# A change to a kernel

A Trainium2 kernel in raw Bass. Each change is traced through the code before it is run; then its result is given, and at the end why.

## The inputs

From the reference program:

~~~python
D_MODEL = 2048
BATCH = 1
SEQ = 256
DEPTH = 1
GRID_W = 64
CTX_LEN = 256
D_FF = 5632
N_MOD = 9
EPS = 1e-6
HG_WIDTH = D_MODEL // 2
HG_HEADS = 8
HG_DK = HG_WIDTH // HG_HEADS
HG_DV = HG_WIDTH // HG_HEADS
CHUNK = 64
HY_WIDTH = D_MODEL - HG_WIDTH
FILT_EMB = 33
FILT_ORDER = 64
DECAY_TARGET = 1e-2
DECAY_FAST_PCT = 0.3
DECAY_SLOW_PCT = 1.5
COL_Q = 3 * HG_WIDTH
COL_G = 4 * HG_WIDTH
COL_HY = 5 * HG_WIDTH
IN_COLS = 5 * HG_WIDTH + 3 * HY_WIDTH
kernel_name = 'hybrid_hgrn2_hyena_macaron_dit'
F32 = jnp.float32
_drawn_inputs = setup_inputs
def setup_inputs(seed: int = 0) -> dict:
    key = jax.random.key(seed)
    ks = iter(jax.random.split(key, 40))
    def nrm(shape, scale):
        return jax.random.normal(next(ks), shape, F32) * scale
    def gain(shape):
        return 1.0 + nrm(shape, 0.02)
    return {
        'x': nrm((BATCH, SEQ, D_MODEL), 1.0),
        'c': nrm((BATCH, D_MODEL), 1.0),
        'ctx': nrm((BATCH, CTX_LEN, D_MODEL), 1.0),
        'c_ctx': nrm((D_MODEL,), 1.0),
        'ada_w': nrm((DEPTH, D_MODEL, N_MOD * D_MODEL), D_MODEL ** -0.5),
        'ada_b': nrm((DEPTH, N_MOD * D_MODEL), 0.02),
        'norm_ffn1': gain((DEPTH, D_MODEL)),
        'ffn1_w1': nrm((DEPTH, D_MODEL, D_FF), D_MODEL ** -0.5),
        'ffn1_w3': nrm((DEPTH, D_MODEL, D_FF), D_MODEL ** -0.5),
        'ffn1_w2': nrm((DEPTH, D_FF, D_MODEL), D_FF ** -0.5),
        'norm_mix': gain((DEPTH, D_MODEL)),
        'w_in': nrm((DEPTH, D_MODEL, IN_COLS), D_MODEL ** -0.5),
        'hg_lb_logits': nrm((2, DEPTH + 1, HG_WIDTH), 0.5),
        'hg_norm': gain((DEPTH, HG_WIDTH)),
        'hy_conv_w': nrm((DEPTH, 3, 3 * HY_WIDTH), 3 ** -0.5),
        'hy_conv_b': nrm((DEPTH, 3 * HY_WIDTH), 0.02),
        'filt_w1': nrm((DEPTH, FILT_EMB, FILT_ORDER), FILT_EMB ** -0.5),
        'filt_b1': nrm((DEPTH, FILT_ORDER), 0.1),
        'filt_w2': nrm((DEPTH, FILT_ORDER, FILT_ORDER), FILT_ORDER ** -0.5),
        'filt_b2': nrm((DEPTH, FILT_ORDER), 0.1),
        'filt_w3': nrm((DEPTH, FILT_ORDER, FILT_ORDER), FILT_ORDER ** -0.5),
        'filt_b3': nrm((DEPTH, FILT_ORDER), 0.1),
        'filt_freq': 1.0 + nrm((DEPTH, FILT_ORDER), 0.1),
        'filt_w_out': nrm((DEPTH, FILT_ORDER, 4 * HY_WIDTH), FILT_ORDER ** -0.5),
        'hy_d': nrm((DEPTH, 2, HY_WIDTH), 0.1),
        'w_out': nrm((DEPTH, D_MODEL, D_MODEL), D_MODEL ** -0.5),
        'norm_ffn2': gain((DEPTH, D_MODEL)),
        'ffn2_w1': nrm((DEPTH, D_MODEL, D_FF), D_MODEL ** -0.5),
        'ffn2_w3': nrm((DEPTH, D_MODEL, D_FF), D_MODEL ** -0.5),
        'ffn2_w2': nrm((DEPTH, D_FF, D_MODEL), D_FF ** -0.5),
        'final_norm': gain((D_MODEL,)),
    }
def setup_inputs(seed=0):
    import zlib
    import numpy as np
    out = dict(_drawn_inputs(seed))
    spreads = {}
    factors = {'ctx': 3.244,
     'norm_ffn1': 5.679,
     'norm_mix': 4.281,
     'hg_norm': 22.471,
     'hy_conv_b': 64.0,
     'filt_b1': 4.866,
     'filt_b2': 3.637,
     'filt_b3': 4.102,
     'filt_freq': 8.0,
     'norm_ffn2': 22.208,
     'final_norm': 7.88}
    for name, (base, spread) in spreads.items():
        noise = np.random.default_rng([zlib.crc32(name.encode()), seed]).standard_normal(out[name].shape)
        drawn = base * np.exp(spread * noise) if base else spread * noise
        out[name] = __import__('jax').numpy.asarray(drawn.astype(out[name].dtype))
    for name, factor in factors.items():
        out[name] = (out[name] * factor).astype(out[name].dtype)
    return out
~~~

## The kernel

This version passes the check below. Parts that the changes do not touch are left out, as marked.

~~~python
from contextlib import ExitStack
import numpy as np
import concourse.bass as bass
from concourse import mybir
F32 = mybir.dt.float32
F32R = mybir.dt.float32r
I32 = mybir.dt.int32
ACT = mybir.ActivationFunctionType
ALU = mybir.AluOpType
P = 128
D = 2048
KB = D // P
SEQ = 256
CTX = 256
TB = SEQ // P
FF = 5632
CHUNK = 256
N_CHUNK = FF // CHUNK
N_MOD = 9
# ... lines 20 to 27 left out
FILT_ORDER = 64
LEVELS = 8
UNIT = 1024
RING = 4
# ... lines 32 to 34 left out
U_CTX = U_FFN1 + 12 * N_CHUNK
U_HG = U_CTX + 12 * PAIRS
U_HY = U_HG + 20 * PAIRS
U_OUT = U_HY + 12 * PAIRS
# ... lines 39 to 48 stand in the diff
    n2 = 2 * SEQ
    t = np.arange(SEQ, dtype=np.float64)
# ... lines 51 to 82 left out
class Units:
    def __init__(self, base, it=0, per=0):
        self.base, self.it, self.per = base, it, per
    def slot(self, j):
        return j % RING
# ... lines 88 to 92 left out
def build(nc, i, out):
    with ExitStack() as life:
        def sem(name):
            return life.enter_context(nc.semaphore(name))
        def sb(name, shape, dt=F32, scope=life):
            return scope.enter_context(nc.sbuf_tensor(name, shape, dt))
# ... lines 99 to 105 left out
        ones_1 = sb("ones_1", [P, P])
        rows = [sb(f"rows{n}", [P, P]) for n in range(3)]
        cols = [sb(f"cols{n}", [P, P]) for n in range(3)]
        mods = sb("mods", [P, N_MOD, KB, 2])
        silu_c = sb("silu_c", [P, KB, 2])
        scale_a = sb("scale_a", [P, 3, KB, 2])
        gate = sb("gate", [P, 3, KB, 2])
# ... lines 113 to 115 left out
        lbe = sb("lbe", [P, 2, 2, HEADS])
        lbt = sb("lbt", [P, 2, HEADS])
# ... lines 118 to 128 stand in the diff
        first = ExitStack()
        dft = sb("dft", [P, T_COLS], scope=first)
        emb = sb("emb", [FILT_EMB, SEQ], scope=first)
        window = sb("window", [P, TB, HY], scope=first)
        fw1 = sb("fw1", [FILT_EMB, FILT_ORDER], scope=first)
        fw23 = sb("fw23", [FILT_ORDER, 2, FILT_ORDER], scope=first)
        fbias = sb("fbias", [FILT_ORDER, 4], scope=first)
        fout = sb("fout", [FILT_ORDER, 2, 512], scope=first)
        hyd_row = sb("hyd_row", [1, 512], scope=first)
        hid = [sb(f"hid{n}", [FILT_ORDER, SEQ], scope=first) for n in range(3)]
# ... lines 139 to 144 left out
        tabs = sb("tabs", [P, TB, 2, 512], scope=first)
        l1inv = sb("l1inv", [P, 512], scope=first)
        tsum = sb("tsum", [P, TB, 512], scope=first)
        tdif = sb("tdif", [P, TB, 512], scope=first)
# ... lines 149 to 223 left out
        bank = [life.enter_context(nc.psum_tensor(f"bank{n}", [P, 512], F32)) for n in range(8)]
        spec_dram = nc.dram_tensor("spec_spill", [2, P, 6, HY], F32, kind="Internal").ap()
        raw_in = [sem(f"raw_in{s}") for s in range(RING)]
        hi_done = sem("hi_done")
# ... lines 228 to 234 stand in the diff
        y_in = sem("y_in")
        tab_in = sem("tab_in")
# ... lines 237 to 248 left out
        fs_in = sem("fs_in")
        fs_taps_pe = sem("fs_taps_pe")
        fs_taps = sem("fs_taps")
        fs_abs = sem("fs_abs")
        fs_l1 = sem("fs_l1")
        fs_inv = sem("fs_inv")
        fs_norm = sem("fs_norm")
        fs_spec = sem("fs_spec")
        fs_out = sem("fs_out")
        fs_dma = sem("fs_dma")
# ... lines 259 to 262 left out
            return {n: sem(f"{tag}_{n}") for n in ("sq", "sum", "mean", "root", "rstd", "xn", "hi", "lo")}
        n1, nctx, nx, n2, nf = [norm_sems(t) for t in ("n1", "nc", "nx", "n2", "nf")]
        mod_done = sem("mod_done")
        def ffn_sems(tag):
            return {n: sem(f"{tag}_{n}") for n in ("silu", "gmul", "ghi", "glo", "bdone", "bfree")}
        fa, fb_ = ffn_sems("ffn1"), ffn_sems("ffn2")
# ... lines 269 to 275 left out
        ms = chain_sems("wout", ("hi", "lo", "res"))
# ... lines 277 to 283 left out
        def col_src(w, kg, c0):
            return w[kg * 4 * P:(kg + 1) * 4 * P, bass.ds(c0, 256)].rearrange("(k p) c -> p k c", p=P)
# ... lines 286 to 298 left out
        def three_pass(o, slot, c0, hi, lo, start, stop):
            nc.tensor.matmul(o, w_hi[slot][:, c0:c0 + P], hi, start=start, stop=False, skip_group_check=True)
            nc.tensor.matmul(o, w_hi[slot][:, c0:c0 + P], lo, start=False, stop=False, skip_group_check=True)
            return nc.tensor.matmul(o, w_lo[slot][:, c0:c0 + P], hi, start=False, stop=stop, skip_group_check=True)
        def col_unit(pe, un, j, kg, outs2, hi, lo, shared):
            pe.wait_ge(lo_done, un.number(j) + 1)
            for k in range(4):
                kb = 4 * kg + k
                for b in range(2):
                    last = three_pass(outs2[b], un.slot(j), k * 256 + b * P, hi(kb), lo(kb),
                                      kb == 0 and (b == 0 or not shared), kb == KB - 1)
            last.then_inc(w_used, 1)
# ... lines 311 to 323 left out
                    nc.vector.tensor_copy(sq_sum[:, 0:ntok], sq[0][:, 0:ntok]).then_inc(s["sum"], 1)
# ... lines 325 to 333 left out
        def modulate_dve(ve, s, which, src, lo, tcs):
# ... lines 335 to 346 left out
            for kb in range(KB):
# ... lines 348 to 355 left out
                ins.then_inc(s["lo"], 1)
        def modulate_act(ac, s, which, hi, tcs):
            shift = (0, 3, 6)[which]
            for kb in range(KB):
                ac.wait_ge(s["xn"], kb + 1)
                for t in range(len(tcs)):
                    ins = nc.scalar.activation(hi(t, kb), xn[kb % 2][:, t * 256:(t + 1) * 256], ACT.Identity,
                                               bias=mods[:, shift, kb, tcs[t]:tcs[t] + 1])
                ins.then_inc(s["hi"], 1)
        n1["hi_ap"] = lambda t, kb: h1_hi[:, t, kb, :]
# ... lines 366 to 379 stand in the diff
                load_unit(sy, un, j, col_src(w1 if j < 4 else w3, j % 4, 0))
            def body(un, c, ada, it):
                for j in range(12):
                    if j < 8:
# ... lines 384 to 432 stand in the diff
                    else:
                        last.then_inc(w_used, 1)
            un = Units(base)
            for j in range(8):
                up(un, j, None)
            def body(un, c, ada, it):
                for j in range(12):
                    if j < 8:
# ... lines 441 to 450 stand in the diff
                down(un, j, j, N_CHUNK - 1)
        def ffn_act(ac, s, base, sil, g, g_hi, ntok, loops):
            def silu(un, j, c):
                ac.wait_ge(w_used, used(un, j))
# ... lines 455 to 461 stand in the diff
                    nc.scalar.activation(g_hi[b][:], g[b][:], ACT.Copy).then_inc(s["ghi"], 1)
            un = Units(base)
            for j in range(8):
                round_unit(ac, un, j + AHEAD)
                if j == 3:
                    silu(un, j, 0)
            ghi(0)
# ... lines 469 to 474 stand in the diff
                        ac.wait_ge(w_used, used(un, j))
                        ghi(c + 1)
            ffn_loops(ac, base, body, loops)
            un = Units(base + 8 + 12 * (N_CHUNK - 1))
            for j in range(4):
# ... lines 480 to 498 stand in the diff
                        ve.wait_ge(s["bdone"], c * 12 + (3 * jj + q + 1))
                    else:
# ... lines 501 to 507 stand in the diff
            for j in range(8):
                rest_unit(ve, un, j + AHEAD)
            gmul(un, 7, 0)
            glo(0)
            def body(un, c, ada, it):
                for j in range(12):
                    rest_unit(ve, un, j + AHEAD)
                    if j == 7:
# ... lines 516 to 524 stand in the diff
            for j in range(4):
                if un.number(j + AHEAD) < U_END:
                    rest_unit(ve, un, j + AHEAD)
                add(un, j, j, N_CHUNK - 1)
# ... lines 529 to 547 left out
        def _(sy):
# ... lines 549 to 561 left out
            with sy.Fori(0, 2) as filt:
                for half in range(2):
                    sy.wait_ge(fs_taps_pe, filt * 8 + (half * 4 + 4))
                    for r in range(2):
                        sy.dma_start(fout[:, r, :],
                                     i["filt_w_out"][0][:, bass.ds(filt * (2 * HY) + (r * HY + half * 512), 512)]
                                     ).then_inc(fs_in, 16)
# ... lines 569 to 577 stand in the diff
                for j in range(12):
                    load_unit(sy, un, j, col_src(w_in, j % 4, it * 256 + HG_COLS[j // 4]))
            with sy.Fori(0, PAIRS) as it:
# ... lines 581 to 595 left out
            sy.wait_ge(fin["dma"], 16 * TB)
# ... lines 597 to 599 left out
        def _(po):
# ... lines 601 to 606 stand in the diff
                total = cg[:].rearrange("p d h t -> p d (h t)")
                for lv in range(LEVELS):
                    m = 1 << lv
                    if lv:
                        po.wait_ge(cs["sum"], it * 24 + 3 * lv)
                    pair = total.rearrange("p d (n s) -> p d n s", s=2)
                    behind, before = halves(csum[:, 0], m)[:, :, 0, :], halves(csum[:, 1], m)[:, :, 1, :]
                    shape = list(behind.shape)
                    nc.gpsimd.tensor_tensor(behind, behind, pair[:, 0, :, 1:2].to_broadcast(shape), ALU.add
                                            ).then_inc(cs["sum"], 1)
# ... lines 617 to 619 left out
                    nc.gpsimd.tensor_tensor(nxt, pair[:, :, :, 0], pair[:, :, :, 1], ALU.add).then_inc(cs["sum"], 1)
                    total = nxt
# ... lines 622 to 626 left out
            with po.Fori(0, PAIRS) as it:
                po.wait_ge(xs["init"], it + 1)
                po.wait_ge(xs["log"], it * 2 + 2)
                for lv in range(LEVELS):
# ... lines 631 to 635 left out
                    behind, before = halves(xe[:, 0], m), halves(xe[:, 1], m)
# ... lines 637 to 645 left out
            po.wait_ge(xs["mix"], 1 + PAIRS)
            po.dma_start(dfty[:], i["t_dft"]).then_inc(ys["tab"], 16)
            with po.Fori(0, PAIRS) as it:
                po.wait_ge(ys["specfree"], it + 1)
                for f in range(2):
                    po.dma_start(spec[:, f, :, :, :].rearrange("p a b c -> p (a b) c"),
                                 spec_dram[f][:, :, bass.ds(it * 256, 256)]).then_inc(ys["spec"], 16)
        SMALL = 16 * (len(ROWS) + 9)
        @block.tensor
# ... lines 655 to 660 stand in the diff
            for n in range(3):
# ... lines 662 to 664 left out
            for n in range(3):
                if n:
                    pe.wait_ge(fm_sin, n)
                nc.tensor.matmul(bank[0][0:FILT_ORDER, 0:SEQ], fw1[:] if n == 0 else fw23[:, n - 1, :],
                                 emb[:] if n == 0 else hid[n - 1][:], start=True, stop=True).then_inc(fm_pe, 1)
# ... lines 670 to 685 left out
            pe.wait_ge(tab_in, 32)
# ... lines 687 to 713 stand in the diff
                            ins = nc.tensor.matmul(bank[5 if (half * 5 + o) % 2 else 7][:],
# ... lines 715 to 723 stand in the diff
            ffn_pe(pe, fa, U_FFN1, lambda k: h1_hi[:, :, k, :], lambda k: h1_lo[:, :, k, :], g1_hi, g1_lo, 512, F1_LOOPS)
            norm_pe(pe, nctx, 256)
            pe.wait_ge(nctx["lo"], KB)
            with pe.Fori(0, PAIRS) as it:
# ... lines 728 to 791 left out
            with pe.Fori(0, PAIRS) as it:
# ... lines 793 to 797 left out
                for f in range(2):
# ... lines 799 to 816 left out
                    for b in range(2):
                        for n, (ri, fb) in enumerate(((0, 0), (0, 1), (1, 0), (1, 1))):
                            tab = (T_ITR, T_ITI)[ri] + fb * 256
# ... lines 820 to 842 left out
        @block.scalar
# ... lines 844 to 849 stand in the diff
            ac.wait_ge(lb_dve, 3)
            nc.scalar.activation(lbe[:], lbe[:], ACT.Exp).then_inc(lb_act, 1)
            for n in range(3):
                ac.wait_ge(fm_dve, 6 * (n + 1))
                nc.scalar.activation(hid[n][:], ang[n % 2][:], ACT.Sin).then_inc(fm_sin, 1)
            for g in range(16):
                ac.wait_ge(tr_done, g + 1)
                dst = x_res if g < 8 else y_res
                nc.scalar.activation(dst[:, 2 * (g % 8):2 * (g % 8) + 2, :].rearrange("p a c -> p (a c)"),
                                     bank[g % 4][:], ACT.Copy).then_inc(tr_out, 1)
            ac.wait_ge(tr_out, 16)
# ... lines 861 to 868 stand in the diff
                                             ).then_inc(fs_out, 1)
                    ac.wait_ge(fs_out, filt * 10 + (half * 5 + 7))
# ... lines 871 to 882 stand in the diff
                ac.wait_ge(w_used, value)
                nc.scalar.activation(k_ap, bank[b][:], ACT.Sigmoid, scale=-1.0)
                nc.scalar.activation(g_ap, bank[b][:], ACT.Sigmoid).then_inc(s["gate"], 1)
                ac.wait_ge(s["gate"], it * 2 + (d + 1))
                ac.wait_ge(s["cur"], it + 1)
                for h in range(2):
                    ins = nc.scalar.activation(g_ap[:, h * 256:(h + 1) * 256], g_ap[:, h * 256:(h + 1) * 256], ACT.Ln,
                                               scale=cur[:, 4 + 2 * d + h:5 + 2 * d + h], bias=cur[:, 2 * d + h:2 * d + h + 1])
                ins.then_inc(s["log"], 1)
                for h in range(2):
                    ins = nc.scalar.activation(k_ap[:, h * 256:(h + 1) * 256], k_ap[:, h * 256:(h + 1) * 256], ACT.Copy,
                                               scale=cur[:, 4 + 2 * d + h:5 + 2 * d + h])
# ... lines 895 to 956 left out
            with ac.Fori(0, PAIRS) as it:
                un = Units(U_HY, it, 12)
                for j in range(12):
                    round_unit(ac, un, j + AHEAD)
                    if j % 4 == 3:
# ... lines 962 to 964 left out
                        for b in range(2):
                            c0 = p * 8 + b * 4
                            ins = nc.scalar.activation(conv[:, p, b, :], bank[p][:, b * 256:(b + 1) * 256], ACT.Identity,
                                                       scale=y_cur[:, c0 + 1:c0 + 2], bias=y_cur[:, c0 + 3:c0 + 4])
                        ins.then_inc(ys["cb"], 1)
                for f in range(2):
                    ac.wait_ge(ys["tpe"], it * 2 + (f + 1))
                    nc.scalar.activation(flat(ut[:]), bank[3][:], ACT.Copy).then_inc(ys["ut"], 1)
            ac.wait_ge(ys["z"], 2 + 2 * PAIRS)
            for n in range(4):
                nc.scalar.activation(m_hi[:, 4 * n:4 * n + 4, :], mix[:, 4 * n:4 * n + 4, :], ACT.Copy).then_inc(ms["hi"], 1)
# ... lines 976 to 979 left out
            ac.wait_ge(ms["res"], 2 + KB // 2)
# ... lines 981 to 987 stand in the diff
                ac.wait_ge(fin["tr"], g + 1)
                nc.scalar.activation(xt[:, a, q * 512:(q + 1) * 512], bank[g % 4][:], ACT.Copy).then_inc(fin["ev"], 1)
# ... lines 990 to 995 stand in the diff
            ve.sem_inc(xs["pred"], 2)
            ve.sem_inc(ys["z"], 2)
            ve.sem_inc(ys["specfree"], 1)
            ve.sem_inc(ms["res"], 2)
            for n in range(3):
                ve.wait_ge(rows_t, n + 1)
                nc.vector.tensor_copy(cols[n][:, 0:N_COLS[n]], bank[n][:, 0:N_COLS[n]]).then_inc(cols_done, 1)
# ... lines 1003 to 1020 left out
            for part in range(3):
                for w in range(4):
                    c0 = w * 24 + part * 8
                    dst = hy_cols[:, :, part * 8:(part + 1) * 8].rearrange("p a (b w) -> p a b w", w=4)[:, :, :, w]
# ... lines 1025 to 1049 left out
                nc.vector.tensor_scalar(r[:], a[:], PI, -PI, ALU.min, ALU.max).then_inc(fm_dve, 1)
            norm_dve(ve, n1, 512)
# ... lines 1052 to 1069 stand in the diff
                    ve.wait_ge(fs_spec, filt * 10 + (half * 5 + 5))
                    nc.vector.tensor_tensor(tsum[:], taps[:, :, 0, :], taps[:, :, 1, :], ALU.add)
                    nc.vector.tensor_tensor(tdif[:], taps[:, :, 1, :], taps[:, :, 0, :], ALU.subtract).then_inc(fs_inv, 1)
                    ve.wait_ge(fs_inv, filt * 8 + (half * 4 + 2))
                    for a in range(TB):
                        nc.vector.tensor_tensor(tsum[:, a, :], tsum[:, a, :], l1inv[:], ALU.mult)
                        ins = nc.vector.tensor_tensor(tdif[:, a, :], tdif[:, a, :], l1inv[:], ALU.mult)
                        ins.then_inc(fs_inv, 1)
# ... lines 1078 to 1115 stand in the diff
            with ve.Fori(0, PAIRS) as it:
                un = Units(U_CTX, it, 12)
                ve.wait_ge(cs["stout"], it + 1)
                nc.vector.tensor_copy(c_cur[:], hg_cols[:, bass.ds(it, 1), :].rearrange("p a c -> p (a c)")).then_inc(cs["cur"], 1)
# ... lines 1120 to 1261 left out
~~~

## The check

Each version is built for the chip and then run in the instruction-level simulator with its race detector on. The run must end, and the outputs must be finite and agree with the reference within bounds. A version can fail by a data race, a semaphore race, a deadlock, NaN or inf, wrong values, a read of memory that it has not written, or a refusal by the build. The simulator fills memory that was never written with NaN and refuses most reads of bytes that still belong to an earlier tile. The race detector takes semaphore waits and drains, with what follows from them, as order. Queue order serves between TensorE's matmuls and transposes, except in the row-tile case below; on another engine it does not order a compute instruction's write after an earlier compute instruction's read, whatever the distance. It also counts as data races, when nothing orders them, two engines on one PSUM bank and 32-partition quadrant, reads included; two matmuls from different row tiles of one tiling mode into one bank and quadrant; and two Pool instructions in which different Q7 cores both read or both write the same 16 partitions, the cores being counted from each operand's start partition. A wait on an engine's compute instruction covers its earlier compute instructions. Most reads of SBUF or PSUM bytes last written under another tensor's name are refused, padding included.

## Change 1, to the kernel above

~~~diff
--- before.py
+++ after.py
@@ -39,10 +39,14 @@
 U_FFN2 = U_OUT + 4 * (KB // 2)
 U_END = U_FFN2 + 12 * N_CHUNK
 ADA_FIRST = 3
-ADA_LOOPS = 16
-ADA_PER = (N_MOD - ADA_FIRST) * (KB // 2) // ADA_LOOPS
+HALF = 1024
+ADA_FIRST_H = 2 * ADA_FIRST
+ADA_BOTH = 4
+ADA_LATENT = 8
 FILT_STEPS = 4
-ADA_STEP = ADA_FIRST * (KB // 2) // FILT_STEPS
+ADA_BODY = 3 * KB
+ADA_PE = (3, 6, 9, 12, 15)
+ADA_EW = KB - len(ADA_PE)
 T_COS, T_SIN, T_COSN, T_SINN, T_ITR, T_ITI = 0, 512, 1024, 1280, 1792, 2304
 T_COLS = 2816
 def shape_tables():
@@ -118,11 +122,15 @@
         hg_cols = sb("hg_cols", [P, PAIRS, 10])
         hy_cols = sb("hy_cols", [P, PAIRS, 24])
         states = sb("states", [P, PAIRS, 4, DK])
-        sq = [sb(f"sq{s}", [P, 512]) for s in range(2)]
+        ada_sum = [states[:, 2 * t:2 * t + 2].rearrange("p a n c -> p (a n c)") for t in range(2)]
+        sq2 = sb("sq2", [P, 2 * 512])
+        sq = [sq2[:, n * 512:(n + 1) * 512] for n in range(2)]
         sq_sum = sb("sq_sum", [P, 512])
         root = sb("root", [P, 512])
         rstd = sb("rstd", [P, 512])
-        xn = [sb(f"xn{s}", [P, 512]) for s in range(2)]
+        xn2 = sb("xn2", [P, 2 * 512])
+        xn = [xn2[:, n * 512:(n + 1) * 512] for n in range(2)]
+        ada_prod = [sq2, xn2]
         ffn1 = ExitStack()
         y_res = sb("y_res", [P, KB, CTX], scope=ffn1)
         ada_raw = [sb(f"ada_raw{s}", [P, UNIT], scope=ffn1) for s in range(RING)]
@@ -228,7 +236,11 @@
         lo_done = sem("lo_done")
         w_used = sem("w_used")
         ada_in = [sem(f"ada_in{s}") for s in range(RING)]
+        ada_x = sem("ada_x")
+        ada_c = sem("ada_c")
+        ada_add = sem("ada_add")
         ada_used = sem("ada_used")
+        ada_pe = sem("ada_pe")
         ada_out = sem("ada_out")
         small_in = sem("small_in")
         x_in = sem("x_in")
@@ -366,14 +378,15 @@
         nctx["hi_ap"] = lambda t, kb: hc_hi[:, kb, :]
         nx["hi_ap"] = lambda t, kb: hx_hi[:, kb, :]
         n2["hi_ap"] = lambda t, kb: h2_hi[:, kb, :]
-        def ffn_loops(eng, base, body, loops):
+        def ffn_loops(eng, base, body, loops, before=lambda ada: None):
             start = 0
             for count, ada in loops:
+                before(ada)
                 with eng.Fori(0, count) as it:
                     body(Units(base + 8 + 12 * start, it, 12), it + start if start else it, ada, it)
                 start += count
-        F1_LOOPS = ((ADA_LOOPS, True), (N_CHUNK - 1 - ADA_LOOPS, False))
-        F2_LOOPS = ((N_CHUNK - 1, False),)
+        F1_LOOPS = ((ADA_BOTH, 2), (ADA_LATENT, 1), (N_CHUNK - 1 - ADA_BOTH - ADA_LATENT, 0))
+        F2_LOOPS = ((N_CHUNK - 1, 0),)
         def ffn_sync(sy, base, w1, w3, w2, loops):
             un = Units(base)
             for j in range(8):
@@ -384,49 +397,101 @@
                         load_unit(sy, un, j, col_src(w1 if j < 4 else w3, j % 4, (c + 1) * CHUNK))
                     else:
                         load_unit(sy, un, j, row_src(w2, c, j - 8))
-                    if ada:
-                        load_ada(sy, ADA0 + j, it, 12, lambda pair: (it * ADA_PER + (pair + ADA_FIRST * KB // 2)) * 256, j)
-            ffn_loops(sy, base, body, loops)
+                    for m in ada_at(j) if ada else ():
+                        sy.wait_ge(ada_x, c * KB + (RING + ADA_FIRST_H * ADA_EW + m - 3))
+                        if ada == 2:
+                            sy.wait_ge(ada_c, c * KB + (RING + ADA_FIRST_H * ADA_EW + m - 3))
+                        load_ada(sy, m, c + ADA_FIRST_H)
+            def before(ada):
+                if ada == 1:
+                    sy.wait_ge(ada_c, RING + ADA_FIRST_H * ADA_EW + ADA_BOTH * KB)
+            if len(loops) > 1:
+                sy.wait_ge(ada_pe, 1 + ADA_FIRST_H)
+            ffn_loops(sy, base, body, loops, before)
             un = Units(base + 8 + 12 * (N_CHUNK - 1))
             for j in range(4):
                 load_unit(sy, un, j, row_src(w2, N_CHUNK - 1, j))
-        ADA0 = ADA_FIRST * KB // 2 * 4
         ada_w = i["ada_w"][0]
-        def load_ada(sy, n0, it, per, col, j):
-            sy.wait_ge(ada_used, it * per + (n0 + 1))
-            sy.dma_start(ada_raw[j % RING][:].rearrange("p (a c) -> p a c", a=4),
-                         col_src(ada_w, j % 4, col(j // 4))).then_inc(ada_in[j % RING], 16)
-        def ada_unit(pe, n0, it, per, j, to):
-            pe.wait_ge(ada_in[j % RING], (it * (per // RING) + (n0 // RING + 1)) * 16)
-            for k in range(4):
-                kb = 4 * (j % 4) + k
-                for b in range(2):
-                    last = nc.tensor.matmul(bank[to][:, 2 * b:2 * b + 2],
-                                            ada_raw[j % RING][:, k * 256 + b * P:k * 256 + (b + 1) * P],
-                                            silu_c[:, kb, :], start=(kb == 0 and b == 0), stop=(kb == KB - 1),
-                                            skip_group_check=True)
-            last.then_inc(ada_used, 1)
-        mods_flat = mods[:].rearrange("p m k t -> p (m k t)")
-        def ada_take(ve, used_value, pair, to):
-            ve.wait_ge(ada_used, used_value)
-            nc.vector.tensor_copy(mods_flat[:, bass.ds(pair * 4, 4)], bank[to][:, 0:4]).then_inc(ada_out, 1)
+        def ada_at(j):
+            return range(2 * j, 2 * j + 2) if j < 8 else ()
+        def load_ada(sy, m, half):
+            sy.dma_start(ada_raw[m % RING][:], ada_w[m % KB * P:(m % KB + 1) * P, bass.ds(half * HALF, HALF)]
+                         ).then_inc(ada_in[m % RING], 16)
+        def ada_landed(eng, m, first, it, per):
+            eng.wait_ge(ada_in[m % RING], (it * (per // RING) + ((first + m) // RING + 1)) * 16)
+        def ew_before(m):
+            return sum(n % KB not in ADA_PE for n in range(m))
+        def pe_before(m):
+            return m - ew_before(m)
+        def first_slot_free(sy, m, it):
+            last = m - RING
+            wrap = ADA_BODY if last < 0 else 0
+            if (last + wrap) % KB in ADA_PE:
+                value = pe_before(last + wrap + 1) - (pe_before(ADA_BODY) if wrap else 0)
+                sy.wait_ge(ada_used, it * pe_before(ADA_BODY) + (RING + value))
+            else:
+                value = ew_before(last + wrap + 1) - (ew_before(ADA_BODY) if wrap else 0)
+                sy.wait_ge(ada_x, it * ew_before(ADA_BODY) + (RING + value))
+                sy.wait_ge(ada_c, it * ew_before(ADA_BODY) + (RING + value))
+        def first_units(ms):
+            return [m for m in ms if m % KB not in ADA_PE]
+        def ada_vector(ve, m, x_done, half):
+            kb = m % KB
+            if kb == 0:
+                ve.wait_ge(ada_pe, half + 1)
+                nc.vector.tensor_scalar(ada_sum[0], ada_raw[m % RING][:], silu_c[:, kb, 0:1], None, ALU.mult
+                                        ).then_inc(ada_x, 1)
+            else:
+                ve.wait_ge(ada_x, x_done)
+                nc.vector.scalar_tensor_tensor(out=ada_sum[0], in0=ada_raw[m % RING][:], scalar=silu_c[:, kb, 0:1],
+                                               in1=ada_sum[0], op0=ALU.mult, op1=ALU.add).then_inc(ada_x, 1)
+        def ada_scalar(ac, m, n, added, half):
+            kb = m % KB
+            if kb == 0:
+                ac.wait_ge(ada_pe, half + 1)
+                dst = ada_sum[1]
+            else:
+                ac.wait_ge(ada_add, added)
+                dst = ada_prod[n % 2][:]
+            nc.scalar.activation(dst, ada_raw[m % RING][:], ACT.Copy, scale=silu_c[:, kb, 1:2]).then_inc(ada_c, 1)
+        def ada_gpsimd(po, n, c_done, added):
+            po.wait_ge(ada_c, c_done)
+            po.wait_ge(ada_add, added)
+            nc.gpsimd.tensor_tensor(ada_sum[1], ada_sum[1], ada_prod[n % 2][:], ALU.add).then_inc(ada_add, 1)
+        def ada_total(pe, to, streams, fresh):
+            for b in range(HALF // P):
+                for t in range(streams):
+                    ins = nc.tensor.matmul(bank[to][:, 2 * b + t:2 * b + t + 1], ada_sum[t][:, b * P:(b + 1) * P],
+                                           ones_1[:, 0:1], start=fresh and b == 0 and t == 0, stop=True,
+                                           skip_group_check=True)
+            ins.then_inc(ada_pe, 1)
+        mods_flat = mods[:].rearrange("p m k t -> p (m k) t")
+        def ada_take(ve, half, to, streams):
+            ve.wait_ge(ada_pe, half + 2)
+            nc.vector.tensor_copy(mods_flat[:, bass.ds(half * 8, 8), 0:streams],
+                                  bank[to][:, 0:16].rearrange("p (b t) -> p b t", t=2)[:, :, 0:streams]).then_inc(ada_out, 1)
+        DOWN = {512: (4, 5, 6), 256: (4, 5, 6, 7)}
+        def up_bank(b, ntok):
+            return bank[b][:, 0:ntok] if ntok == 512 else bank[b // 2][:, b % 2 * 256:(b % 2 + 1) * 256]
         def ffn_pe(pe, s, base, hi, lo, g_hi, g_lo, ntok, loops):
+            downs = DOWN[ntok]
             def out(b):
-                return bank[b][:, 0:ntok]
+                return up_bank(b, ntok)
             def up(un, j, c):
                 if c is not None and j in (0, 4):
                     pe.wait_ge(s["silu"] if j == 0 else s["gmul"], c * 2 + 2)
                 b0 = 0 if j < 4 else 2
-                col_unit(pe, un, j, j % 4, [out(b0), out(b0 + 1)], hi, lo, False)
+                col_unit(pe, un, j, j % 4, [out(b0), out(b0 + 1)], hi, lo, ntok == 256)
             def down(un, j, jj, c):
                 if jj == 0:
                     pe.wait_ge(s["glo"], c * 2 + 2)
                 pe.wait_ge(lo_done, un.number(j) + 1)
                 for q in range(4):
                     d = 4 * jj + q
-                    pe.wait_ge(s["bfree"], c * KB + (d + 1))
+                    before = d - len(downs) if d >= len(downs) else 15 - (15 - d) % len(downs) - KB
+                    pe.wait_ge(s["bfree"], c * KB + (before + 1 + KB))
                     for f in range(2):
-                        last = three_pass(bank[4 + d % 2][:, 0:ntok], un.slot(j), f * 512 + q * P,
+                        last = three_pass(bank[downs[d % len(downs)]][:, 0:ntok], un.slot(j), f * 512 + q * P,
                                           g_hi[f][:], g_lo[f][:], f == 0, f == 1)
                     if q < 3:
                         last.then_inc(s["bdone"], 1)
@@ -441,10 +506,12 @@
                         up(un, j, c)
                     else:
                         down(un, j, j - 8, c)
-                    if ada:
-                        if j % 4 == 0:
-                            pe.wait_ge(ada_out, it * ADA_PER + (ADA_FIRST * KB // 2 + j // 4 + 1 - (j > 0)))
-                        ada_unit(pe, ADA0 + j, it, 12, j, 6 + j // 4 % 2)
+                    if ada and j == 10:
+                        pe.wait_ge(ada_x, c * KB + (RING + ADA_FIRST_H * ADA_EW + KB))
+                        if ada == 2:
+                            pe.wait_ge(ada_add, c * (KB - 1) + (1 + ADA_FIRST_H * (ADA_EW - 1) + KB - 1))
+                        pe.wait_ge(ada_out, c + (ADA_FIRST_H + 1))
+                        ada_total(pe, 7, ada, True)
             ffn_loops(pe, base, body, loops)
             un = Units(base + 8 + 12 * (N_CHUNK - 1))
             for j in range(4):
@@ -455,7 +522,7 @@
                 for b in range(2):
                     if not (isinstance(c, int) and c == 0):
                         ac.wait_ge(s["gmul"], c * 2 + (b + 1 - 2))
-                    nc.scalar.activation(sil[b][:], bank[b][:, 0:ntok], ACT.Silu).then_inc(s["silu"], 1)
+                    nc.scalar.activation(sil[b][:], up_bank(b, ntok), ACT.Silu).then_inc(s["silu"], 1)
             def ghi(c):
                 for b in range(2):
                     ac.wait_ge(s["gmul"], c * 2 + (b + 1))
@@ -469,6 +536,10 @@
             def body(un, c, ada, it):
                 for j in range(12):
                     round_unit(ac, un, j + AHEAD)
+                    for m in ada_at(j) if ada == 2 else ():
+                        ada_landed(ac, m, ADA_FIRST_H * KB, c, KB)
+                        added = 0 if m <= 1 else m - 2
+                        ada_scalar(ac, m, m - 1, c * (KB - 1) + (1 + ADA_FIRST_H * (ADA_EW - 1) + added), c + ADA_FIRST_H)
                     if j == 3:
                         silu(un, j, c + 1)
                     if j == 11:
@@ -480,19 +551,20 @@
                 if un.number(j + AHEAD) < U_END:
                     round_unit(ac, un, j + AHEAD)
         def ffn_dve(ve, s, base, sil, g, g_hi, g_lo, ntok, res, gt, loops):
-            ve.sem_inc(s["bfree"], 2)
+            ve.sem_inc(s["bfree"], KB)
+            downs = DOWN[ntok]
             def gmul(un, j, c):
                 ve.wait_ge(w_used, used(un, j))
                 for b in range(2):
                     ve.wait_ge(s["silu"], c * 2 + (b + 1))
-                    nc.vector.tensor_tensor(g[b][:], sil[b][:], bank[2 + b][:, 0:ntok], ALU.mult).then_inc(s["gmul"], 1)
+                    nc.vector.tensor_tensor(g[b][:], sil[b][:], up_bank(2 + b, ntok), ALU.mult).then_inc(s["gmul"], 1)
             def glo(c):
                 for b in range(2):
                     ve.wait_ge(s["ghi"], c * 2 + (b + 1))
                     nc.vector.tensor_tensor(g_lo[b][:], g[b][:], g_hi[b][:].bitcast(F32), ALU.subtract).then_inc(s["glo"], 1)
             def add(un, j, jj, c):
                 if jj == 0:
-                    ve.wait_ge(s["bfree"], c * KB + 2)
+                    ve.wait_ge(s["bfree"], c * KB + KB)
                 for q in range(4):
                     d = 4 * jj + q
                     if q < 3:
@@ -501,7 +573,7 @@
                         ve.wait_ge(w_used, used(un, j))
                     for t, part in enumerate(res):
                         ins = nc.vector.scalar_tensor_tensor(
-                            out=part[:, d, :], in0=bank[4 + d % 2][:, t * 256:(t + 1) * 256],
+                            out=part[:, d, :], in0=bank[downs[d % len(downs)]][:, t * 256:(t + 1) * 256],
                             scalar=gate[:, gt, d, t:t + 1], in1=part[:, d, :], op0=ALU.mult, op1=ALU.add)
                     ins.then_inc(s["bfree"], 1)
             un = Units(base)
@@ -516,9 +588,11 @@
                         gmul(un, j, c + 1)
                     if j >= 8:
                         add(un, j, j - 8, c)
-                    if ada and j % 4 == 3:
-                        ada_take(ve, it * 12 + (ADA0 + j + 1 + RING),
-                                 it * ADA_PER + (ADA_FIRST * KB // 2 + j // 4), 6 + j // 4 % 2)
+                    for m in ada_at(j) if ada else ():
+                        ada_landed(ve, m, ADA_FIRST_H * KB, c, KB)
+                        ada_vector(ve, m, c * KB + (RING + ADA_FIRST_H * ADA_EW + m), c + ADA_FIRST_H)
+                if ada:
+                    ada_take(ve, c + ADA_FIRST_H, 7, ada)
                 glo(c + 1)
             ffn_loops(ve, base, body, loops)
             un = Units(base + 8 + 12 * (N_CHUNK - 1))
@@ -569,9 +643,9 @@
                     sy.wait_ge(fs_norm, filt * 2 + (half + 1))
                     sy.dma_start(hyd_row[:], i["hy_d"][0][bass.ds(filt, 1), half * 512:(half + 1) * 512]
                                  ).then_inc(fs_hyd, 16)
-                    for j in range(4 * ADA_STEP):
-                        load_ada(sy, half * 4 * ADA_STEP + j, filt, 8 * ADA_STEP,
-                                 lambda pair: (filt * (2 * ADA_STEP) + (half * ADA_STEP + pair)) * 256, j)
+                    for m in range(24 * half, 24 * half + 24):
+                        first_slot_free(sy, m, filt)
+                        load_ada(sy, m, filt * 3 + m // KB)
             ffn_sync(sy, U_FFN1, i["ffn1_w1"][0], i["ffn1_w3"][0], i["ffn1_w2"][0], F1_LOOPS)
             with sy.Fori(0, PAIRS) as it:
                 un = Units(U_CTX, it, 12)
@@ -601,6 +675,17 @@
             nc.gpsimd.memset(ones_d[:], 1.0 / D).then_inc(memsets, 1)
             nc.gpsimd.memset(ones_h[:], 1.0 / DK).then_inc(memsets, 1)
             nc.gpsimd.memset(ones_1[:], 1.0).then_inc(memsets, 1)
+            po.sem_inc(ada_add, 1)
+            with po.Fori(0, 2) as filt:
+                for m in first_units(range(ADA_BODY)):
+                    if m % KB:
+                        n = ew_before(m) - (m // KB + 1)
+                        ada_gpsimd(po, n, filt * (3 * ADA_EW) + (RING + ew_before(m) + 1),
+                                   filt * (3 * (ADA_EW - 1)) + (1 + n))
+            with po.Fori(0, ADA_BOTH) as it:
+                for m in range(1, KB):
+                    ada_gpsimd(po, m - 1, it * KB + (RING + ADA_FIRST_H * ADA_EW + m + 1),
+                               it * (KB - 1) + (1 + ADA_FIRST_H * (ADA_EW - 1) + m - 1))
             with po.Fori(0, PAIRS) as it:
                 po.wait_ge(cs["log"], it * 2 + 2)
                 po.wait_ge(cs["init"], it + 1)
@@ -655,6 +740,7 @@
         def _(pe):
             pe.sem_inc(w_used, RING)
             pe.sem_inc(ada_used, RING)
+            pe.sem_inc(ada_pe, 1)
             pe.sem_inc(fs_taps_pe, 4)
             pe.sem_inc(fs_spec, 5)
             pe.wait_ge(small_in, SMALL)
@@ -687,27 +773,21 @@
             pe.wait_ge(n1["root"], 1)
             with pe.Fori(0, 2) as filt:
                 for half in range(2):
-                    def ada_pairs(first, count):
-                        for pair in range(first, first + count):
-                            pe.wait_ge(ada_out, filt * (2 * ADA_STEP) + (half * ADA_STEP + pair + 1))
-                            for j in range(4 * pair, 4 * pair + 4):
-                                ada_unit(pe, half * 4 * ADA_STEP + j, filt, 8 * ADA_STEP, j, 6)
-                    ada_pairs(0, 1)
-                    pe.wait_ge(fs_in, filt * 64 + (half * 32 + 32))
-                    pe.wait_ge(fs_taps, filt * 8 + (half * 4 + 4))
-                    for a in range(TB):
-                        for r in range(2):
-                            nc.tensor.matmul(bank[2 * a + r][:], hid[2][:, a * P:(a + 1) * P], fout[:, r, :],
-                                             start=True, stop=True).then_inc(fs_taps_pe, 1)
-                    ada_pairs(1, 2)
-                    pe.wait_ge(fs_abs, filt * 2 + (half + 1))
-                    for n in range(4):
-                        ins = nc.tensor.matmul(bank[4][:], ones_1[:], tabs[:, n // 2, n % 2, :], start=(n == 0), stop=(n == 3))
-                    ins.then_inc(fs_l1, 1)
-                    ada_pairs(3, 1)
-                    pe.wait_ge(fs_norm, filt * 2 + (half + 2))
-                    for o, (tab, part) in enumerate(((T_COS, tsum), (T_COS + P, tsum), (T_SIN, tdif), (T_SIN + P, tdif),
-                                                     (T_COSN, tsum))):
+                    def units(*ms):
+                        for m in ms:
+                            if m % KB == ADA_PE[0]:
+                                pe.wait_ge(ada_out, filt * 3 + (m // KB + 1))
+                            ada_landed(pe, m, 0, filt, ADA_BODY)
+                            for b in range(HALF // P):
+                                ins = nc.tensor.matmul(bank[6][:, 2 * b:2 * b + 2], ada_raw[m % RING][:, b * P:(b + 1) * P],
+                                                       silu_c[:, m % KB, :], start=(m % KB == ADA_PE[0] and b == 0),
+                                                       stop=False, skip_group_check=True)
+                            ins.then_inc(ada_used, 1)
+                    def total(h):
+                        pe.wait_ge(ada_x, filt * (3 * ADA_EW) + (RING + (h + 1) * ADA_EW))
+                        pe.wait_ge(ada_add, filt * (3 * (ADA_EW - 1)) + (1 + (h + 1) * (ADA_EW - 1)))
+                        ada_total(pe, 6, 2, False)
+                    def spectra(o, tab, part):
                         pe.wait_ge(fs_out, filt * 10 + (half * 5 + o + 1))
                         for a in range(TB):
                             step = 256 if tab != T_COSN else P
@@ -715,9 +795,33 @@
                                                    dft[:, tab + a * step:tab + a * step + P], part[:, a, :],
                                                    start=(a == 0), stop=(a == 1))
                         ins.then_inc(fs_spec, 1)
-                        if o == 2:
-                            ada_pairs(4, 1)
-                    ada_pairs(5, 1)
+                    if half:
+                        units(25)
+                    pe.wait_ge(fs_in, filt * 64 + (half * 32 + 32))
+                    pe.wait_ge(fs_taps, filt * 8 + (half * 4 + 4))
+                    for a in range(TB):
+                        for r in range(2):
+                            nc.tensor.matmul(bank[2 * a + r][:], hid[2][:, a * P:(a + 1) * P], fout[:, r, :],
+                                             start=True, stop=True).then_inc(fs_taps_pe, 1)
+                    units(*((28, 31) if half else (3,)))
+                    if half:
+                        total(1)
+                    pe.wait_ge(fs_abs, filt * 2 + (half + 1))
+                    for n in range(4):
+                        ins = nc.tensor.matmul(bank[4][:], ones_1[:], tabs[:, n // 2, n % 2, :], start=(n == 0), stop=(n == 3))
+                    ins.then_inc(fs_l1, 1)
+                    units(*((35, 38) if half else (6, 9)))
+                    pe.wait_ge(fs_norm, filt * 2 + (half + 2))
+                    spectra(0, T_COS, tsum)
+                    spectra(1, T_COS + P, tsum)
+                    spectra(2, T_SIN, tdif)
+                    units(41 if half else 12)
+                    spectra(3, T_SIN + P, tdif)
+                    spectra(4, T_COSN, tsum)
+                    units(*((44, 47) if half else (15,)))
+                    total(2 if half else 0)
+                    if not half:
+                        units(19, 22)
             pe.wait_ge(fs_taps, 20)
             pe.wait_ge(fs_out, 22)
             pe.wait_ge(n1["lo"], KB)
@@ -844,6 +948,7 @@
         def _(ac):
             ac.sem_inc(cs["stout"], 1)
             ac.sem_inc(fs_out, 2)
+            ac.sem_inc(ada_c, RING)
             ac.wait_ge(cols_done, 3)
             nc.scalar.activation(silu_c[:, :, 0], cols[2][:, 96:112], ACT.Silu)
             nc.scalar.activation(silu_c[:, :, 1], cols[2][:, 112:128], ACT.Silu).then_inc(silu_done, 1)
@@ -861,8 +966,17 @@
             norm_act(ac, n1, [x_res, y_res], 512)
             with ac.Fori(0, 2) as filt:
                 for half in range(2):
+                    def products(first, end):
+                        for m in first_units(range(first, end)):
+                            ada_landed(ac, m, 0, filt, ADA_BODY)
+                            n = ew_before(m) - (m // KB + 1)
+                            ada_scalar(ac, m, n, filt * (3 * (ADA_EW - 1)) + (1 + max(n - 1, 0)), filt * 3 + m // KB)
+                    products(24 * half, 24 * half + 4)
                     ac.wait_ge(fs_tz, filt * 2 + (half + 1))
                     nc.scalar.activation(tabs[:], taps[:], ACT.Abs).then_inc(fs_abs, 1)
+                    products(24 * half + 4, 24 * half + 13)
+                    if half:
+                        ac.wait_ge(fs_dma, filt * 64 + 32)
                     for o in range(5):
                         ac.wait_ge(fs_spec, filt * 10 + (half * 5 + o + 6))
                         nc.scalar.activation(spec_out[:, o, :], bank[5 if (half * 5 + o) % 2 else 7][:], ACT.Copy
@@ -871,12 +985,13 @@
                     dst = spec_dram[bass.ds(filt, 1)].rearrange("a p s c -> (a p) s c")[:, :, half * 512:(half + 1) * 512]
                     ac.dma_start(dst[:, 0:5, :], spec_out[:]).then_inc(fs_dma, 16)
                     ac.dma_start(dst[:, 5:6, :], spec_out[:, 1:2, :]).then_inc(fs_dma, 16)
-                    ac.wait_ge(fs_dma, filt * 64 + (half * 32 + 32))
+                    products(24 * half + 13, 24 * half + 24)
+                ac.wait_ge(fs_dma, filt * 64 + 64)
             for j in range(AHEAD):
                 round_unit(ac, Units(0), j)
             modulate_act(ac, n1, 0, n1["hi_ap"], (0, 1))
             ffn_act(ac, fa, U_FFN1, s1, g1, g1_hi, 512, F1_LOOPS)
-            ac.wait_ge(fa["bfree"], 2 + KB * N_CHUNK)
+            ac.wait_ge(fa["bfree"], KB + KB * N_CHUNK)
             norm_act(ac, nctx, [y_res], 256)
             modulate_act(ac, nctx, 1, nctx["hi_ap"], (1,))
             def gates(s, it, d, b, k_ap, g_ap, cur, value):
@@ -981,7 +1096,7 @@
             norm_act(ac, n2, [x_res], 256)
             modulate_act(ac, n2, 2, n2["hi_ap"], (0,))
             ffn_act(ac, fb_, U_FFN2, s2, g2, g2_hi, 256, F2_LOOPS)
-            ac.wait_ge(fb_["bfree"], 2 + KB * N_CHUNK)
+            ac.wait_ge(fb_["bfree"], KB + KB * N_CHUNK)
             norm_act(ac, nf, [x_res], 256)
             for g in range(8):
                 a, q = g // 4, g % 4
@@ -990,6 +1105,7 @@
         @block.vector
         def _(ve):
             ve.sem_inc(ada_out, 1)
+            ve.sem_inc(ada_x, RING)
             ve.sem_inc(fs_taps, 4)
             ve.sem_inc(fs_norm, 1)
             ve.sem_inc(xs["mix"], 1)
@@ -1052,18 +1168,20 @@
             ve.wait_ge(tab_in, 32)
             with ve.Fori(0, 2) as filt:
                 for half in range(2):
-                    def take(pair):
-                        value = filt * (8 * ADA_STEP) + (half * 4 * ADA_STEP + 4 * pair + 4 + RING)
-                        ada_take(ve, value, filt * (2 * ADA_STEP) + (half * ADA_STEP + pair), 6)
-                    take(0)
+                    def sums(first, end):
+                        for m in first_units(range(24 * half + first, 24 * half + end)):
+                            ada_landed(ve, m, 0, filt, ADA_BODY)
+                            ada_vector(ve, m, filt * (3 * ADA_EW) + (RING + ew_before(m)), filt * 3 + m // KB)
+                    sums(0, 4)
                     for n in range(4):
                         ve.wait_ge(fs_taps_pe, filt * 8 + (half * 4 + n + 5))
                         nc.vector.tensor_tensor(taps[:, n // 2, n % 2, :], bank[n][:],
                                                 window[:, n // 2, half * 512:(half + 1) * 512], ALU.mult).then_inc(fs_taps, 1)
                     ve.wait_ge(fs_taps, filt * 8 + (half * 4 + 8))
                     nc.vector.memset(taps[0:1, 0, 1, :], 0.0).then_inc(fs_tz, 1)
-                    take(1)
-                    take(2)
+                    sums(4, 8)
+                    if half:
+                        ada_take(ve, filt * 3 + 1, 6, 2)
                     ve.wait_ge(fs_l1, filt * 2 + (half + 1))
                     nc.vector.reciprocal(l1inv[:], bank[4][:]).then_inc(fs_inv, 1)
                     ve.wait_ge(fs_tz, filt * 2 + (half + 1))
@@ -1078,38 +1196,40 @@
                     ve.wait_ge(fs_inv, filt * 8 + (half * 4 + 4))
                     ve.wait_ge(fs_hyd, filt * 32 + (half * 16 + 16))
                     nc.vector.tensor_tensor(tsum[0:1, 0, :], tsum[0:1, 0, :], hyd_row[:], ALU.add).then_inc(fs_norm, 1)
-                    take(3)
-                    take(4)
-                    take(5)
-            def finish_mods(m0, m1):
+                    sums(8, 16)
+                    if not half:
+                        ada_take(ve, filt * 3, 6, 2)
+                    sums(16, 24)
+                    if half:
+                        ada_take(ve, filt * 3 + 2, 6, 2)
+            def finish_mods(m0, m1, both):
                 for t in range(2):
-                    for m in range(m0, m1):
+                    for m in range(m0, m1 if t == 0 else both):
                         bias = cols[0][:, m * KB:(m + 1) * KB] if m < 8 else cols[1][:, 0:KB]
                         ins = nc.vector.tensor_tensor(mods[:, m, :, t], mods[:, m, :, t], bias, ALU.add)
                 ins.then_inc(mod_done, 1)
-            def norm_scale(which, m):
+            def norm_scale(which, m, streams):
                 g = C_GAIN[which]
-                for t in range(2):
-                    ins = nc.vector.scalar_tensor_tensor(out=scale_a[:, which, :, t], in0=mods[:, m, :, t], scalar=1.0,
-                                                         in1=cols[1][:, g:g + KB], op0=ALU.add, op1=ALU.mult)
-                return ins
-            ve.wait_ge(ada_out, 1 + ADA_FIRST * KB // 2)
-            finish_mods(0, ADA_FIRST)
+                for t in range(streams):
+                    nc.vector.scalar_tensor_tensor(out=scale_a[:, which, :, t], in0=mods[:, m, :, t], scalar=1.0,
+                                                   in1=cols[1][:, g:g + KB], op0=ALU.add, op1=ALU.mult)
+            ve.wait_ge(ada_out, 1 + ADA_FIRST_H)
+            finish_mods(0, ADA_FIRST, ADA_FIRST)
             ve.wait_ge(mod_done, 1)
-            norm_scale(0, 1)
+            norm_scale(0, 1, 2)
             nc.vector.tensor_scalar(gate[:, 0], mods[:, 2], 0.5, None, ALU.mult).then_inc(mod_done, 1)
             for j in range(AHEAD):
                 rest_unit(ve, Units(0), j)
             ve.wait_ge(mod_done, 2)
             modulate_dve(ve, n1, 0, [x_res, y_res], lambda t, kb: h1_lo[:, t, kb, :], (0, 1))
             ffn_dve(ve, fa, U_FFN1, s1, g1, g1_hi, g1_lo, 512, [x_res, y_res], 0, F1_LOOPS)
-            ve.wait_ge(ada_out, 1 + N_MOD * KB // 2)
-            finish_mods(ADA_FIRST, N_MOD)
+            ve.wait_ge(ada_out, 1 + 2 * N_MOD)
+            finish_mods(ADA_FIRST, N_MOD, 5)
             ve.wait_ge(mod_done, 3)
-            norm_scale(1, 4)
-            norm_scale(2, 7)
+            norm_scale(1, 4, 2)
+            norm_scale(2, 7, 1)
             nc.vector.tensor_copy(gate_x[:], mods[:, 5, :, 0])
-            nc.vector.tensor_scalar(gate[:, 2], mods[:, 8], 0.5, None, ALU.mult).then_inc(mod_done, 1)
+            nc.vector.tensor_scalar(gate[:, 2, :, 0], mods[:, 8, :, 0], 0.5, None, ALU.mult).then_inc(mod_done, 1)
             norm_dve(ve, nctx, 256)
             ve.wait_ge(mod_done, 4)
             modulate_dve(ve, nctx, 1, [y_res], lambda t, kb: hc_lo[:, kb, :], (1,))
~~~

### Trace

1. Hunks in order.
- Constants: 1024-column halves; of each 16 row blocks PE takes kb 3, 6, 9, 12, 15 in the filter loop, so `ADA_EW` = 11.
- Buffers: `ada_sum` views `states`; `sq2` and `xn2` merge the old pairs and double as `ada_prod`.
- Semaphores: `ada_x`, `ada_c`, `ada_add` and `ada_pe` are new.
- Loops: F1 becomes 4 + 8 + 9 trips, and `before` is added.
- Helpers: loads, `first_slot_free`, DVE sums, ACT products, Pool adds, PE totals, takes.
- FFN: down banks 4-6 or 4-7, packed up banks for 256 tokens, `bfree` starts at 16, total in bank 7.
- Filter loop: sync, Pool, PE, ACT and DVE orders rewritten, with `fs_dma` waits moved.
- Modulation: `finish_mods` and `norm_scale` restricted by stream.

2. Halves and mods. The filter loop makes halves 0-5 (m 0-2). Four double trips make 6-9 (m 3, 4), and eight single trips make 10-17 (m 5-8). `ada_out` ends at 1 + 18, as `1 + 2 * N_MOD` asks. Stream 1 of m 5-8 is unwritten. `finish_mods(..., 5)`, `norm_scale(2, 7, 1)` and `gate[:, 2, :, 0]` avoid it, and FFN2 has one residual part, judging by its 256 tokens. Closed on the printed lines.

3. Sums and products. Can the next half overwrite `ada_sum` while PE reads it? kb 0 waits `ada_pe` ≥ half + 1. The total of half h brings the semaphore to h + 2, so all h earlier totals are done. A product at m = 4 has n = 2 and waits `ada_add` ≥ 2, which is add 0 finished, freeing `sq2`. Filt 1 starts at 31, after all 30 adds. In the FFN, m = 1 and 2 wait for all previous adds, while m = 3 waits for one more. The parity restart is safe.

4. Aliases. Is `xn2` overwritten under `modulate_act`, whose reads are on ACT itself? The first FFN product follows a `silu` that waits `w_used`. PE's FFN starts after `pe.wait_ge(n1["lo"], KB)`. The body that orders lo after hi is left out; lo is the remainder after hi, so it presumably waits. For `silu_c`, ACT's `ac.wait_ge(tr_out, 16)` covers its own earlier writes.

5. Bank 6. m = 3, b = 0 carries `start=True` and clears the bank bits. b = 1-7 then overwrite their columns, later kb values accumulate, and the ones-matmul adds the vector part. `units(19)` waits `ada_out` ≥ 2, after take 0; m = 35 waits 3, after take 1. The Trainium skill's PSUM page supports the single first flag with disjoint columns.

6. Down banks. With three banks, d = 0 waits c·16 + 16, which is previous d = 15; d = 1 waits c·16 + 14, which is previous d = 13. With four, d = 0 follows d = 12. FFN2's shared up bank sets start only at kb 0, b 0, so its second half overwrites. All three counts agree with the `bfree` base of 16.

7. Filter loop, filt 0, half 0. The question is whether the serial sync loads can starve one engine.
- Loads 0-3 are free at the initial counts.
- Load 6 needs unit 2, done by DVE `sums(0, 4)` and ACT `products(0, 4)`.
- Load 9 needs unit 5, covered by `sums(4, 8)` and `products(4, 13)`.
- Load 12 needs unit 8. ACT does it before its spectrum copies; DVE does it straight after incrementing `fs_norm`.

So PE's `units(12)` between spectra 2 and 3 proceeds. Units 13 and 14 run on ACT after its copies; PE needs them only at `total(0)`, after all five spectra. This half completes. `units(19, 22)` follow it, with units 16 and 18 released once `ada_pe` is 2.

8. Filt 0, half 1, up to the spectra. PE runs `units(25)`, the taps, `units(28, 31)` and `total(1)`. ACT runs `products(24, 28)`, the Abs, then `products(28, 37)`. Unit 32 waits `ada_pe` ≥ 3, given by `total(1)`. Load 36 needs DVE's unit 32, done after DVE's `fs_norm`, which requires only PE's l1 matmul. PE's `units(35, 38)` need load 38, hence unit 34; ACT and DVE both reach it. Spectra 0, 1 and 2 can then issue.

9. Filt 0, half 1, `units(41 if half else 12)`. PE waits `ada_in[1]` ≥ (41 // 4 + 1)·16 = 176. Slot 1 receives units 1, 5, ..., 37, 41: eleven loads, so load 41 itself must land. Sync runs `first_slot_free(sy, 41, 0)`: last = 37 and 37 % 16 = 5, not in `ADA_PE`. The elementwise branch therefore waits `ada_c` ≥ 4 + `ew_before(38)`. The first 32 units have 22 elementwise ones, and kb 0-5 without 3 add five, giving 27. The wait is 31.

10. Has ACT reached 31 by then? `products(24 * half + 4, 24 * half + 13)` is range(28, 37), whose last unit is 36. `ew_before(37)` = 26, so `ada_c` is 30. Unit 37 is in `products(24 * half + 13, 24 * half + 24)`, after `for o in range(5)`. Copy o = 3 waits `fs_spec` ≥ 5 + 3 + 6 = 14. The initial 5, five from half 0 and spectra 0-2 make 13. The fourteenth is spectra(3), which PE issues only after unit 41. No other engine increments `ada_c`, and each engine takes its stream in order.

The cycle is closed: PE at unit 41 awaits load 41; sync awaits ACT's product 37; ACT awaits spectra(3); spectra(3) stands behind PE's unit 41. Half 0 escaped because unit 12 reuses the slot of unit 8, whereas half 1's unit 41 stands at offset 17 and reuses offset 13, the first excluded unit.

11. Remaining places. In the FFN, load m waits through m − 4, giving c·16 + 70 + m − 3, and `before` waits `ada_c` = 134 ahead of the single-stream loop. Sync issues weight j before adaptation blocks 2j and 2j + 1, while DVE at j − 2 first handles unit j − 2 + `AHEAD`. That order fits only for `AHEAD` up to 2, and the value is left out. The place lies after the filter loop and does not bear on the first failure.

12. Weighing. The value and bank changes checked above mostly close, and no earlier race appeared in the printed lines. The cycle in half 1 of the first filter trip depends on no timing: 30 is the highest `ada_c` can reach and 31 is required. The forecast is a hang in the filter loop, before FFN1 begins.

Verdict before the run: it deadlocks (chance of passing: 3 in 100).

### Result

The version deadlocked.

~~~text
DeadlockException: Deadlock detected!
simulate(): machine quiescent with 38 timeline(s) still parked — deadlock:
  Core 0: ACT waits for PE, PE waits for SP, SP waits for ACT.
  The program has branches, so an instruction said to be still to come may never run.
  Core 0: ACT is stuck at I-7106 (Activation, kernel.py:982): fs_spec (Sem140) is 13 and must be >= 14. PE
~~~

## Trying a fix

Steps 9 and 10 found this cycle: the message's ACT line has `fs_spec` at 13 needing 14, copy o = 3, and its PE, SP, ACT ring matches. The message is cut after PE. Product 37 must precede the copies, so offset 13 moves into the earlier range.

~~~diff
--- before.py
+++ after.py
@@ -975,5 +975,5 @@
                     ac.wait_ge(fs_tz, filt * 2 + (half + 1))
                     nc.scalar.activation(tabs[:], taps[:], ACT.Abs).then_inc(fs_abs, 1)
-                    products(24 * half + 4, 24 * half + 13)
+                    products(24 * half + 4, 24 * half + 14)
                     if half:
                         ac.wait_ge(fs_dma, filt * 64 + 32)
@@ -986,5 +986,5 @@
                     ac.dma_start(dst[:, 0:5, :], spec_out[:]).then_inc(fs_dma, 16)
                     ac.dma_start(dst[:, 5:6, :], spec_out[:, 1:2, :]).then_inc(fs_dma, 16)
-                    products(24 * half + 13, 24 * half + 24)
+                    products(24 * half + 14, 24 * half + 24)
                 ac.wait_ge(fs_dma, filt * 64 + 64)
             for j in range(AHEAD):
~~~

Product 37 needs load 37, freed by unit 33 on both engines before any spectrum, so `ada_c` reaches 31 and load 41 can go. In half 0, product 13 needs only PE's unit 9, issued before the spectra, and unit 8, which DVE takes after `fs_norm`. Counts and totals stay the same. The main risk is hidden until now: the FFN load order fits only `AHEAD` up to 2. A pass is likelier than not. Chance of passing: 72 in 100.

The patched version passed the check.

The run confirms that the cycle is gone and that no other failure of the check was behind it; the patched version was not run on a chip. The patch cures the fault. In half 0 it also moves product 13 ahead of the copies, which that half does not need. Moving `units(41 if half else 12)` behind `spectra(4, T_COSN, tsum)` would open the same cycle by the code's order; that was not run.

In the try, "needs only" speaks of the loads alone: product 13 also waits `ada_add` ≥ 8, that is seven adds on Pool, which follow ACT's earlier products.

## Why change 1 failed

Each stream meets its waits in written order, so a wait whose missing increment stands behind that same wait, through other engines, can never be met. The rule comes from the code's order and counts and depends on no timing. Before the change SP's adaptation loads waited on `ada_used` alone, which PE raised by its own matmuls; none waited on a count that ACT raises. A chip would hang too; the Trainium skill's page on debugging hangs names unsatisfiable semaphore waits as a cause.

The trace in hindsight. Steps 9 and 10 decided it, and their numbers recount correctly.

Step 8 is false in "which requires only PE's l1 matmul": before the `fs_norm` increment DVE also waits `fs_spec` ≥ 10 and `fs_hyd` ≥ 32 in that half. The first is met by 5 + 5; SP issues the second load before load 24. The conclusion stands.

Step 4 rested on the left-out body of `modulate_dve` ("presumably waits"), and step 11 on the left-out `AHEAD`. The pass of the patched version, which keeps both places, shows no failure there under the check.

To carry over. When a ring load is shared by several consumers whose work is interleaved with another handshake, take each load that an engine awaits mid-handshake, find the unit that last held its slot, do the same for the loads that the same stream issues before it, and check that every consumer of those units runs before its own wait on the rest of the handshake. Do this for each unrolled half separately, since the offsets differ (12 reuses 8, but 41 reuses 37).
